# A change to a kernel

A Trainium2 kernel in raw Bass. Each change is traced through the code before it is run; then its result is given, and at the end why.

## The inputs

From the reference program:

~~~python
D_MODEL = 1024
BATCH = 1
SEQ = 256
DEPTH = 2
GRID_W = 64
CTX_LEN = 256
N_MIXERS = 2
N_A_LAYERS = (DEPTH + 1) // 2
N_B_LAYERS = DEPTH // 2
D_FF = 2816
N_MOD = 9
EPS = 1e-6
ROPE_BASE = 10000.0
Q_BLOCK = 128
NEG_INF = -1e30
A_HEADS = 8
A_HEAD_DIM = 64
A_V_DIM = 2 * A_HEAD_DIM
A_QKV_COLS = 3 * A_HEADS * A_V_DIM
A_WIDTH = A_HEADS * A_V_DIM
B_Q_HEADS = 16
B_KV_HEADS = 4
B_HEAD_DIM = 64
B_GROUP = B_Q_HEADS // B_KV_HEADS
B_QKV_COLS = (B_Q_HEADS + 2 * B_KV_HEADS) * B_HEAD_DIM
B_WIDTH = B_Q_HEADS * B_HEAD_DIM
WINDOW = 128
BAND_BLOCK = 128
N_BRANCH = 4
A_HEADS_2 = 4
A_HEAD_DIM_2 = 128
A_WIDTH_2 = A_HEADS_2 * A_HEAD_DIM_2
IDX_HEADS = 4
IDX_DIM = 64
TOPK_MAX = 256
CB_WIDTH = 512
CB_CONV = 31
CC_WIDTH = 512
CC_CONV = 3
SB_HEADS = 4
SB_HEAD_DIM = 128
SB_WIDTH = SB_HEADS * SB_HEAD_DIM
FFN_CONV = 3
ROPE_THETA = 500000.0
ROT_FRACTION_DIV = 4
BLOCK_Q = 128
NORM_EPS = 1e-6
N_IN = sum(SPLIT_SIZES)
_drawn_inputs = setup_inputs
def setup_inputs(seed=0):
    out = dict(first_inputs(seed))
    for name, value in second_inputs(seed + 1).items():
        if name != "x":
            out[name + "_2"] = value
    return out
def setup_inputs(seed=0):
    import zlib
    import numpy as np
    out = dict(_drawn_inputs(seed))
    spreads = {}
    factors = {'b_q_gain': 6.836,
     'b_k_gain': 6.495,
     'b_sink': 8.0,
     'g_qa_2': 7.305,
     'g_ka_2': 6.951,
     'g_kidx_2': 3.006,
     'cb_conv_b_2': 2.858,
     'cb_ln_b_2': 5.791}
    for name, (base, spread) in spreads.items():
        noise = np.random.default_rng([zlib.crc32(name.encode()), seed]).standard_normal(out[name].shape)
        drawn = base * np.exp(spread * noise) if base else spread * noise
        out[name] = __import__('jax').numpy.asarray(drawn.astype(out[name].dtype))
    for name, factor in factors.items():
        out[name] = (out[name] * factor).astype(out[name].dtype)
    return out
~~~

## The kernel

This version passes the check below. Parts that the changes do not touch are left out, as marked.

~~~python
import math
from collections import Counter
import numpy as np
import concourse.bass as bass
from concourse import mybir
from concourse.alu_op_type import AluOpType as ALU
F32 = mybir.dt.float32
F32R = mybir.dt.float32r
I32 = mybir.dt.int32
ACT = mybir.ActivationFunctionType
AX = mybir.AxisListType.X
P = 128
D = 1024
KC = D // P
SEQ = 256
CTX = 256
BOTH = SEQ + CTX
DEPTH = 2
D_FF = 2816
PARTS = (slice(0, SEQ), slice(SEQ, BOTH))
# ... lines 21 to 23 left out
MODC = N_MOD * KC
# ... lines 25 to 30 left out
HD = 64
# ... lines 32 to 39 left out
RING = 3
# ... lines 41 to 135 left out
class Unit:
    def __init__(self, run, j):
        self.run, self.j, self.at = run, j, run.first + j
        self.t0 = run.t0 + j
        self.slot = self.t0 % RING
        self.low = self.t0 % RAWS
        self.count = self.t0 + 1
        self.out = run.f0 + j + 1
def build(nc, x_t, vecs, consts, positions, cond_rows, ada_first, ada_t, pre_wi, pre_wo, post_wi, post_wo, a_w_qkv, a_w_o, b_w_qkv, b_w_o,
# ... lines 145 to 157 left out
    units, psum_users, program, ada_units, chunks = [], [], [], [], []
    class Stage:
        def __init__(self, kind, run=None, N=SEQ, h=None, name=None, l=None, gate=None, gain=None, waits=(), x=None, ready=None,
                     after=None, mod=None, layer=None, which=None, wi=None, wo=None, dim=None, dest=None, ch0=0, rot=None, cos=None,
# ... lines 162 to 170 left out
            self.gate, self.gain, self.waits, self.ready, self.after, self.mod = gate, gain, waits, ready, after, mod
# ... lines 172 to 182 left out
    def add(run, filler=()):
        run.t0 = len(units)
        units.extend((run, j) for j in range(run.n))
# ... lines 186 to 196 left out
    def ada(which):
# ... lines 198 to 202 left out
        s.steps = []
# ... lines 204 to 215 left out
        return s.takes(ada_done=run.n, ada_rows=2 * len(which), ada_turned=len(which), mods_summed=len(which),
                       mods_ready=sum(w in (1, 2, 4, 7, 8) for w in which))
# ... lines 218 to 220 left out
        s.steps = [(w, c) for w in which for c in range(KC)]
        chunks.extend((layer, w * KC + c) for w, c in s.steps)
        return s.takes(dot_done=2 * len(s.steps), mods_kept=len(which), mods_ready=sum(w in (1, 2, 4, 7, 8) for w in which))
    def share_of(filler, i, n):
        todo = [(a, k) for a in filler for k in range(len(a.steps))]
# ... lines 226 to 230 left out
        s.parts = PARTS if after is not None and N == BOTH else (slice(0, N),)
# ... lines 232 to 235 left out
    def norm(N, after, mod=None, gain=None, before="ffn_in"):
        st = statistics(N, after) if after is not None else None
        s = Stage("norm", N=N, after=after, mod=mod, gain=gain, next=before)
        s.parts, s.st = PARTS if N == BOTH else (slice(0, N),), st
        n = KC * len(s.parts)
        s.takes(h_lo=n, h_hi_act=n)
        s.takes(**(dict(h_scaled=n) if mod is None else dict(scaled_ready=n, h_modulated=n)))
        if after is not None:
            after.next = s
        s.h = ("h_lo", s.b["h_lo"], s)
        norms.append(s.h)
        return s
# ... lines 248 to 268 left out
    def plan_layer0():
# ... lines 270 to 272 left out
        norm(BOTH, None, mod=(0, 0))
        x = ffn(BOTH, pre_wi[0], pre_wo[0], (0, 2), fills=([(0, range(2, 4))], [(0, range(4, 5))], [(0, range(5, 8))], []))
        norm(BOTH, x, mod=(0, 1), before="heads")
# ... lines 276 to 280 left out
        s = Stage("diff", waits=[("head_done", dk.b["head_done"] + 4), ("psum_read_act", dv.run.f0 + 4)])
# ... lines 282 to 286 left out
        norm(BOTH, x, mod=(0, 2))
# ... lines 288 to 290 left out
        norm(BOTH, x, mod=(1, 0))
        x = ffn(BOTH, pre_wi[1], pre_wo[1], (1, 2), fills=([(1, range(5, 7))], [], [(1, range(7, 9))], []))
        norm(BOTH, x, mod=(1, 1), before="heads")
# ... lines 294 to 304 left out
        norm(SEQ, x, mod=(1, 2))
# ... lines 306 to 308 left out
        counts.update(angle_step=4 * 8 + 3, angle_done=4)
        return x
    def plan_second(l, x):
        w = w_in[l]
        nt = SEQ // P
        norm(SEQ, x, gain=f"g_mix{l}", before="glu")
# ... lines 315 to 357 left out
        t = Stage("stick", waits=[("s_out", a.b["s_out"] + HEADS2), (oc_gates.run.free, oc_gates.run.f0 + 4)],
# ... lines 359 to 366 left out
        n = Stage("layernorm", l=l, waits=[("od_out", t.b["od_out"] + HEADS2), ("conv_steps", g.b["conv_steps"] + CB_TAPS),
# ... lines 368 to 380 left out
        norm(SEQ, x, gain=f"g_ffn{l}", before="conv_in")
# ... lines 382 to 410 left out
    h_hi, h_lo = place("h_hi", (KC, BOTH), dt=F32R), place("h_lo", (KC, BOTH), dt=F32R)
    vec_sb, con_sb = place("vec_sb", (N_VEC,)), place("con_sb", (N_CON,))
    mod_sb = [place(f"mod_sb{i}", (MODC, 2)) for i in range(DEPTH)]
# ... lines 414 to 443 left out
    sq, rstd, scaled = tmp("sq", 0, (4, BOTH)), tmp("rstd", 8, (BOTH,)), tmp("scaled", 10, (2, BOTH))
# ... lines 445 to 448 left out
    full = tmp("full", 14, (RING, BOTH))
# ... lines 450 to 466 left out
    pm = nc.alloc_psum_tensor("pm", [P, 2, 512], F32)
# ... lines 468 to 476 left out
    def con(name):
        if name in ANGLES:
            return angles[:, ANGLES.index(name), :]
        o, w = CON[name]
        return con_sb[:, o:o + w]
    landed_sem = [nc.alloc_semaphore(f"raw_landed{i}") for i in range(RAWS)]
    chunk_landed = [nc.alloc_semaphore(f"chunk_landed{i}") for i in range(2)]
    S = {name: nc.alloc_semaphore(name) for name in counts}
# ... lines 485 to 525 left out
        return dict(h=(h_hi, h_lo), act=(act_hi, act_lo), **branch)[s.x or "h"]
# ... lines 527 to 534 left out
    with block:
        @block.sync
        def _(sp):
# ... lines 538 to 540 left out
            for kind, n in loads:
                if kind == "chunk":
                    layer, at_f = chunks[n]
                    if n >= 2:
                        sp.wait_ge(S["dot_done"], 2 * n - 2)
                    sp.dma_start(chunk_w[n % 2], ada_t[layer][at_f * P:(at_f + 1) * P, :]).then_inc(chunk_landed[n % 2], 16)
# ... lines 547 to 557 left out
                whole, landing, _ = raw_of(kind, n)
# ... lines 559 to 568 left out
        def _(pe):
# ... lines 570 to 604 left out
            def square_sums(st, p):
# ... lines 606 to 610 left out
                pe.matmul(pm[:, 0, tok], con("ones"), square_sum[:, tok], start=True, stop=True).then_inc(S["square_summed"], 1)
            def opening(s, x):
                norm = s.opens
                name, count, _ = norm.h
                u, v = Unit(s.run, 0), Unit(s.run, 1)
                if s.N == BOTH:
                    between = (KC - 2, norm.st, 1) if norm.st is not None else None
                    open_unit(u)
                    part(u, x, PARTS[0], (name, count), between)
                    open_unit(v)
                    part(v, x, PARTS[0])
                    part(u, x, PARTS[1], (name, count + KC)).then_inc(unit_done, 1)
                    part(v, x, PARTS[1]).then_inc(unit_done, 1)
                    return
                if norm.deferred is not None:
                    open_unit(u)
                    part(u, x, PARTS[0], (name, count)).then_inc(unit_done, 1)
                    open_unit(v)
                    part(v, x, PARTS[0], None, (1, norm.st, 1)).then_inc(unit_done, 1)
# ... lines 630 to 632 left out
                rounded = norm.b["h_hi_act"]
# ... lines 634 to 641 left out
                for k in range(KC):
                    pe.wait_ge(S["h_hi_act"], rounded + k + 1)
# ... lines 644 to 651 left out
            def ending(s, x):
                u, v = Unit(s.run, s.run.n - 2), Unit(s.run, s.run.n - 1)
# ... lines 654 to 659 left out
            def apart(u, x, p, st=None):
                for m in range(u.run.cols // P):
                    for k in range(u.run.kc):
                        last = products(u, x, PARTS[p], k, m, ps[u.slot][:, p, m * SEQ:(m + 1) * SEQ])
# ... lines 664 to 686 left out
            def ada_step(s, k):
                kind, j, bank_i, before = s.steps[k]
# ... lines 689 to 698 left out
                                         start=j % 2 == 0, stop=j % 2 == 1)
                    last.then_inc(S["ada_done"], 1)
                    return
                for c in range(KC):
                    last = pe.matmul(o[:, 2 * c:2 * c + 2], rows[:, c * P:(c + 1) * P], con("fold"), start=True, stop=True)
                last.then_inc(S["ada_turned"], 1)
# ... lines 705 to 714 stand in the diff
                waits_of(pe, s)
                if s.opens is not None:
                    opening(s, x)
                    start = 2
                if s.next is not None and len(s.next.parts) == 2:
                    end -= 2
                if s.x == "act" and s.N == SEQ:
                    shared_last(s, x, ready)
                    start = 2
                for j in range(start, end):
                    dense(Unit(s.run, j), s.N, x, ready)
# ... lines 726 to 732 stand in the diff
                    open_unit(u)
                    for k in range(last):
                        if u.j == 0:
                            pe.wait_ge(S[ready[0]], ready[1] + k + 1)
                        products(u, x, PARTS[0], k, 0)
                pe.wait_ge(S[ready[0]], ready[1] + last + 1)
                for u in two:
                    products(u, x, PARTS[0], last, 0).then_inc(unit_done, 1)
            def heads(s):
# ... lines 742 to 744 left out
                if s.opens is not None:
                    opening(s, (h_hi, h_lo))
                for j in range(run.n):
                    if s.opens is None or j >= 2:
                        dense(Unit(run, j), N, (h_hi, h_lo), ready)
                    if j:
                        head_products(s, j - 1)
                    elif s.tail:
                        head_products(s.tail, s.tail.run.n - 1)
            def head_products(s, i):
# ... lines 755 to 757 left out
                if s.dim:
# ... lines 759 to 763 left out
                    ones = con("blocks" if s.dim == HD else "ones")
                    for m in range(nm):
                        last = pe.matmul(pm[:, m, 0:N], ones, sq[:, two + m, 0:N], start=True, stop=True)
# ... lines 767 to 770 left out
                for m in range(nm):
                    last = pe.matmul(ps[Unit(run, i).slot][:, 0, m * SEQ:(m + 1) * SEQ], rot_gain[:, s.i % 2, :] if s.gain else con(s.rot),
                                     kept[:, two + m, 0:SEQ], start=True, stop=True)
                last.then_inc(S["head_rotated"], 1)
            def values(s):
                run = s.run
                for j in range(run.n):
                    u = Unit(run, j)
                    open_unit(u)
                    for i in range(s.tiles):
                        o = ps[u.slot][:, i // 2, (i % 2) * run.cols:(i % 2 + 1) * run.cols]
                        tok = slice(i * P, (i + 1) * P)
                        for k in range(KC):
                            hi, lo = weights(w_hi[u.slot], u, k, 0, run.cols), weights(w_lo[u.low], u, k, 0, run.cols)
                            pe.matmul(o, h_hi[:, k, tok], hi, start=k == 0, stop=False)
                            pe.matmul(o, h_hi[:, k, tok], lo, start=False, stop=False)
                            last = pe.matmul(o, h_lo[:, k, tok], hi, start=False, stop=k == KC - 1)
# ... lines 788 to 794 left out
            def diff(s):
# ... lines 796 to 808 left out
                def turn(i):
# ... lines 810 to 813 left out
                    for k in range(n):
                        last = pe.transpose(bank[4][:, k * P:(k + 1) * P], attn[:, i % 2, k * P:(k + 1) * P], con("ident"))
                    last.then_inc(S["attn_turned"], 1)
                def weigh(i):
# ... lines 818 to 822 left out
                    for n, k in enumerate(tiles):
                        last = pe.matmul(pm[:, h % 2, qt * P:(qt + 1) * P], v_lat[:, k, h * P:(h + 1) * P],
# ... lines 825 to 827 left out
                def head_out(i):
                    h, step = divmod(i - 7, 4)
                    if step == 0 and 0 <= h < A_HEADS:
                        pe.wait_ge(S["out_squares"], b["out_squares"] + h + 1)
                        pe.matmul(pm[:, h % 2, :], con("ones"), qk[:, KC + h, :], start=True, stop=True).then_inc(S["out_sums"], 1)
# ... lines 833 to 844 left out
            def soft(s):
# ... lines 846 to 854 left out
                def turn(i):
# ... lines 856 to 890 left out
            def pairs(s):
# ... lines 892 to 906 left out
                def turn(i):
# ... lines 908 to 969 left out
            def cc(s):
# ... lines 971 to 979 left out
            def stick(s):
# ... lines 981 to 989 left out
                def sums(h):
# ... lines 991 to 995 left out
                    pe.matmul(o[:, 0:SEQ], con("suffix"), m[:, 0:SEQ], start=True, stop=False)
                    pe.matmul(o[:, 0:SEQ], con("ones"), m[:, SEQ:], start=False, stop=True)
                    pe.matmul(o[:, SEQ:], con("suffix"), m[:, SEQ:], start=True, stop=True).then_inc(S["z_sums"], 1)
                def weigh(h):
# ... lines 1000 to 1002 left out
                    for k in range(2):
                        last = pe.matmul(pm[:, h % 2, 0:SEQ], values_of("sv", k, slice(h * P, (h + 1) * P)),
# ... lines 1005 to 1026 left out
            def column_sums(s):
                waits_of(pe, s)
                for c in range(4):
                    last = pe.matmul(pm[:, 0, 0:SEQ], con("ones"), cb_sum[:, c, :], start=c == 0, stop=c == 3)
                last.then_inc(S["ln_sum"], 1)
            def column_squares(s):
                for c in range(4):
                    pe.wait_ge(S["ln_sq"], s.b["ln_sq"] + c + 1)
                    last = pe.matmul(pm[:, 1, 0:SEQ], con("ones"), ln_t[:, c, :], start=c == 0, stop=c == 3)
# ... lines 1036 to 1039 left out
            todo = dict(ada=ada, ffn_in=dense_run, proj=dense_run, heads=heads, values=values, diff=diff, soft=soft, pairs=pairs,
                        iw=iw, glu=dense_run, cc=cc, plain=plain, gates=gates, stick=stick,
                        branch=branch_out, conv_in=dense_run)
            for s in stages:
                if s.kind in todo:
                    todo[s.kind](s)
        @block.scalar
        def _(act):
            LOG_EXP = "natural_log_exp_and_others"
            def rsqrt(o, mean_square, log_signal, log_count, signal):
                nc.scalar.activation(o, mean_square, ACT.Ln, bias=con("eps")).then_inc(S[log_signal], 1)
                act.wait_ge(S[log_signal], log_count)
                nc.scalar.activation(o, o, ACT.Exp, scale=-0.5).then_inc(S[signal], 1)
            def split(u):
                if u is None:
                    return
                n = u.run.kc * u.run.cols
                whole, landing, count = raw_of("unit", u.t0)
                act.wait_ge(landing, count)
                if u.t0 >= RING:
                    act.wait_ge(unit_done, u.count - RING)
                nc.scalar.copy(w_hi[u.slot][:, 0:n], whole[:, 0:n]).then_inc(hi_ready, 1)
            def split_ahead(u):
                split(next_split(u))
# ... lines 1064 to 1071 left out
                last.then_inc(S[s.run.free], 1)
            def ada(s):
                for kind, j, bank_i, _ in s.steps:
                    if kind == "row" and j % 2:
                        i, half = divmod(j // 2, 2)
                        act.wait_ge(S["ada_done"], j + 1)
                        if half == 0 and i:
# ... lines 1079 to 1085 stand in the diff
            def squares(st, chunks, tok, name, count):
                b = st.b["square_added"]
                for c in chunks:
                    act.wait_ge(S[name], count)
                    if c >= 4:
                        act.wait_ge(S["square_added"], b + c - 3)
                    nc.scalar.activation(sq[:, c % 4, tok], xs[:, c, tok], ACT.Square, scale=D ** -0.5).then_inc(S["squares_ready"], 1)
            def deviations(st, p):
                tok = st.parts[p]
                act.wait_ge(S["square_summed"], st.b["square_summed"] + p + 1)
                rsqrt(rstd[:, tok], pm[:, 0, tok], "log_ready", st.b["log_ready"] + p + 1, "rstd_ready")
            def statistics(s):
                if s.after is not None:
# ... lines 1099 to 1102 left out
                for c in range(KC):
                    if c >= 4:
                        act.wait_ge(S["square_added"], b + c - 3)
                    nc.scalar.activation(sq[:, c % 4, :], xs[:, c, :], ACT.Square, scale=D ** -0.5).then_inc(S["squares_ready"], 1)
                deviations(s, 0)
            def mods_known(s):
                if s.mod is not None:
                    act.wait_ge(S["mods_summed"], s.b["mods_summed"])
                    if s.b["mods_kept"]:
                        act.wait_ge(S["mods_kept"], s.b["mods_kept"])
                    act.wait_ge(S["mods_ready"], s.b["mods_ready"])
            def rounded(s, p, c):
                tok, at_c = s.parts[p], p * KC + c
                if s.mod is None:
                    act.wait_ge(S["h_scaled"], s.b["h_scaled"] + at_c + 1)
                    nc.scalar.copy(h_hi[:, c, tok], full[:, c % RING, tok]).then_inc(S["h_hi_act"], 1)
                    return
                layer, which = s.mod
                shift = mod_sb[layer][:, 3 * which * KC + c, p:p + 1]
# ... lines 1122 to 1127 stand in the diff
                                     scale=scale).then_inc(S["h_modulated"], 1)
            def next_table(s):
                if s.next in ("ffn_in", "conv_in"):
                    nc.scalar.preload_act_table(ACT.Silu)
                elif s.next == "glu":
                    nc.scalar.preload_act_table(ACT.Sigmoid)
            def norm(s):
                if s.after is not None:
                    return
                mods_known(s)
# ... lines 1138 to 1143 stand in the diff
                if norm is None:
                    sweep(act, run, split_ahead)
                    return
                st, per = norm.st, run.cols // P
                two = len(norm.parts) == 2
                whole = slice(0, s.N)
                for j in range(run.n - 1 if two else run.n):
                    split_ahead(Unit(run, j))
# ... lines 1152 to 1163 left out
                squares(st, u, PARTS[0], "lat_kept", st.b["lat_kept"] + 1)
                squares(st, v, PARTS[0], "lat_kept", st.b["lat_kept"] + 2)
                deviations(st, 0)
                mods_known(norm)
                for c in range(KC):
                    rounded(norm, 0, c)
                    if c == KC // 2:
                        squares(st, u, PARTS[1], run.free, run.f0 + run.n - 1)
                squares(st, v, PARTS[1], run.free, run.f0 + run.n)
                split_ahead(Unit(run, run.n - 1))
# ... lines 1174 to 1179 left out
            def ffn_in(s):
                N, b, run = s.N, s.b, s.run
                def silu(u):
# ... lines 1183 to 1186 left out
                    if u.j >= RING:
                        act.wait_ge(S["act_lo"], u.j + (b["act_lo"] + 1 - RING))
                    nc.scalar.activation(sil[:, u.j % RING, 0:N], ps[u.slot][:, 0, 0:N],
# ... lines 1190 to 1193 left out
            def heads(s):
# ... lines 1195 to 1198 left out
                for j in range(run.n):
                    u = Unit(run, j)
# ... lines 1201 to 1207 left out
                    if s.dim:
                        act.wait_ge(S["head_kept"], b["head_kept"] + j + 1)
                        nc.scalar.activation(sq[:, two, 0:N], kept[:, two, 0:N], ACT.Square,
                                             scale=s.dim ** -0.5).then_inc(S["head_squares"], 1)
# ... lines 1212 to 1216 left out
                    elif s.tail:
# ... lines 1218 to 1221 left out
            def deviation(s, i):
# ... lines 1223 to 1228 left out
                rsqrt(hr[:, 0:nm, 0:N], pm[:, 0:nm, 0:N], "head_log", b["head_log"] + i + 1, "head_rstd")
            def values(s):
                run = s.run
                for j in range(run.n):
                    u = Unit(run, j)
# ... lines 1234 to 1247 left out
            def diff(s):
# ... lines 1249 to 1257 left out
                def keep(h):
                    act.wait_ge(S["out_head"], b["out_head"] + h + 1)
                    nc.scalar.copy(qk[:, h, :], pm[:, h % 2, :]).then_inc(S["out_kept"], 1)
                def head_out(i):
                    h, step = divmod(i - 6, 4)
                    if step == 0 and 0 <= h < A_HEADS:
                        act.wait_ge(S["out_kept"], b["out_kept"] + h + 1)
                        nc.scalar.activation(qk[:, KC + h, :], qk[:, h, :], ACT.Square, scale=P ** -0.5).then_inc(S["out_squares"], 1)
# ... lines 1266 to 1269 left out
                for i in range(NI):
# ... lines 1271 to 1274 left out
                    for c in range(2):
                        r = 2 * (i % 2) + c
                        nc.scalar.activation(probs[:, r, 0:n], bank[r][:, 0:n], ACT.Exp, bias=stats[:, 16 + r:17 + r],
                                             scale=HD ** -0.5, accum_out=stats[:, 20 + r:21 + r]).then_inc(S["probs_ready"], 1)
# ... lines 1279 to 1323 left out
            def pairs(s):
# ... lines 1325 to 1329 left out
                for i in range(n):
# ... lines 1331 to 1334 left out
                    for side in range(2):
                        nc.scalar.activation(probs[:, r + side, :], ps[i % 2][:, side, :], ACT.Exp, bias=stats[:, 12 + r + side:13 + r + side],
                                             scale=HD ** -0.5, accum_out=stats[:, 20 + r + side:21 + r + side]).then_inc(S["s_probs"], 1)
# ... lines 1338 to 1348 left out
            def index_relu(s, q):
                b = s.b
                act.wait_ge(S["idx_scores"], b["idx_scores"] + q + 1)
                for pair in range(2):
                    nc.scalar.activation(rels[q][:, 2 * pair:2 * pair + 2, :], pm[:, :, pair * SEQ:(pair + 1) * SEQ], ACT.Relu,
                                         scale=(HD * HEADS2) ** -0.5).then_inc(S["idx_relu"], 1)
            def glu(s):
                b = s.b
                def gate(u):
                    split_ahead(u)
                    act.wait_ge(unit_done, u.count)
                    if u.j >= RING:
                        act.wait_ge(S[s.run.free], u.out - RING)
                    nc.scalar.activation(sil[:, u.j % RING, 0:SEQ], ps[u.slot][:, 1, 0:SEQ], ACT.Sigmoid).then_inc(S["glu_sig"], 1)
                sweep(act, s.run, gate)
            def cc(s):
                b = s.b
                def first(u):
# ... lines 1367 to 1373 left out
                    nc.scalar.copy(sil[:, u.j % RING, 0:SEQ], ps[u.slot][:, 0, 0:SEQ]).then_inc(S["cc_gate"], 1)
# ... lines 1375 to 1380 left out
            def plain(s):
                sel = s.select
                act.wait_ge(S["iw_turned"], sel.b["iw_turned"] + 1)
                nc.scalar.copy(iw_sb, pm[:, 1, 0:2 * HEADS2].rearrange("p (t h) -> p t h", t=2)).then_inc(S["iw_kept"], 1)
# ... lines 1385 to 1391 left out
            def stick(s):
                b = s.b
                def kept(h):
# ... lines 1395 to 1398 left out
                    nc.scalar.activation(z_s[:, r, :], bank[r], ACT.Copy, scale=P ** -0.5).then_inc(S["z_kept"], 1)
# ... lines 1400 to 1451 left out
            def column_squares(s):
                for c in range(4):
                    act.wait_ge(S["ln_mid"], s.b["ln_mid"] + c + 1)
                    nc.scalar.activation(ln_t[:, c, :], cb_sum[:, c, :], ACT.Square,
                                         scale=512 ** -0.5).then_inc(S["ln_sq"], 1)
# ... lines 1457 to 1461 left out
            def activated(s):
                b = s.b
                for c in range(4):
                    act.wait_ge(S["ln_out"], b["ln_out"] + c + 1)
                    nc.scalar.activation(cb_sum[:, c, :], cb_sum[:, c, :], ACT.Silu, bias=vec(f"ln_b{s.l}", c),
                                         scale=vec(f"ln_g{s.l}", c)).then_inc(S["ln_act"], 1)
# ... lines 1468 to 1482 left out
            def merged_hi(s, j):
                for c in (2 * j, 2 * j + 1):
                    act.wait_ge(S["merged"], s.ready[1] + j + 1)
                    nc.scalar.copy(h_hi[:, c, 0:SEQ], merged[:, c, :]).then_inc(S["m_hi"], 1)
# ... lines 1487 to 1497 left out
            def conv_in(s):
                b, run = s.b, s.run
                def keep(u):
                    split_ahead(u)
                    act.wait_ge(unit_done, u.count)
                    if u.j >= RING:
                        act.wait_ge(S["act_lo"], u.j + (b["act_lo"] + 1 - RING))
# ... lines 1505 to 1509 left out
            todo = dict(ada=ada, statistics=statistics, norm=norm, ffn_in=ffn_in, heads=heads, values=values, diff=diff, soft=soft, pairs=pairs,
                        iw=iw, glu=glu, cc=cc, plain=plain, stick=stick, gates=gates,
                        conv_in=conv_in, proj=proj, branch=branch_splits)
# ... lines 1513 to 1520 left out
        def _(dve):
            def split(u):
                if u is None:
                    return
                n = u.run.kc * u.run.cols
                dve.wait_ge(hi_ready, u.count)
                whole, _, _ = raw_of("unit", u.t0)
                nc.vector.tensor_tensor(w_lo[u.low][:, 0:n], whole[:, 0:n], w_hi[u.slot][:, 0:n].bitcast(F32),
                                        ALU.subtract).then_inc(lo_ready, 1)
            def split_ahead(u):
                split(next_split(u))
# ... lines 1532 to 1557 left out
            def adjust(one, which):
                if which % 3 == 1:
                    nc.vector.tensor_scalar(one, one, 1.0, None, ALU.add).then_inc(S["mods_ready"], 1)
                elif which in (2, 8):
                    nc.vector.tensor_scalar(one, one, 0.5, None, ALU.mult).then_inc(S["mods_ready"], 1)
            def ada(s):
                dve.wait_ge(vec_landed, 16)
                for i, which in enumerate(s.which):
                    part = slice(which * KC, (which + 1) * KC)
                    one = mod_sb[0][:, part, :]
                    dve.wait_ge(S["ada_turned"], i + 1)
                    nc.vector.tensor_tensor(one, ADA_BANKS[s.steps[5 * i + 4][2]][:, 0:2 * KC].rearrange("p (c s) -> p c s", s=2),
                                            vec("ada_b0")[:, part].unsqueeze(2).broadcast_to([P, KC, 2]),
                                            ALU.add).then_inc(S["mods_summed"], 1)
                    if which in (1, 2, 4, 7, 8):
                        dve.wait_ge(S["mods_summed"], i + 1)
                    adjust(one, which)
            def dots(s, k):
                which, c = s.steps[k]
                n, b = s.first + k, s.b
                at_f = which * KC + c
# ... lines 1579 to 1581 left out
                for st in range(2):
                    if n:
                        dve.wait_ge(S["dot_done"], 2 * n + st - 1)
                    nc.vector.scalar_tensor_tensor(dot_t[st], chunk_w[n % 2], 1.0, cond_all[:, st, :], ALU.mult, ALU.mult,
                                                         accum_out=mod_sb[s.layer][:, at_f, st:st + 1]).then_inc(S["dot_done"], 1)
                if c < KC - 1:
                    return
                at_w = s.which.index(which)
                part = slice(which * KC, (which + 1) * KC)
                one = mod_sb[s.layer][:, part, :]
                dve.wait_ge(S["dot_done"], 2 * n + 2)
                nc.vector.tensor_tensor(one, one, vec(f"ada_b{s.layer}")[:, part].unsqueeze(2).broadcast_to([P, KC, 2]),
                                        ALU.add).then_inc(S["mods_kept"], 1)
                if which in (1, 2, 4, 7, 8):
                    dve.wait_ge(S["mods_kept"], b["mods_kept"] + at_w + 1)
                adjust(one, which)
# ... lines 1598 to 1609 left out
            def statistics(s):
                if s.after is None:
                    add_squares(s, range(KC), slice(0, s.N), 0)
            def scale(s, p, c):
                tok, at_c = s.parts[p], p * KC + c
                if s.mod is None:
                    if c >= RING:
                        dve.wait_ge(S["h_lo"], s.b["h_lo"] + at_c - RING + 1)
                    nc.vector.scalar_tensor_tensor(full[:, c % RING, tok], xs[:, c, tok], vec(s.gain, c), rstd[:, tok],
                                                   ALU.mult, ALU.mult).then_inc(S["h_scaled"], 1)
# ... lines 1620 to 1625 stand in the diff
                dve.wait_ge(S["h_hi_act"], s.b["h_hi_act"] + at_c + 1)
                if s.mod is not None:
                    dve.wait_ge(S["h_modulated"], s.b["h_modulated"] + at_c + 1)
                nc.vector.tensor_tensor(h_lo[:, c, tok], full[:, c % RING, tok], h_hi[:, c, tok].bitcast(F32),
                                        ALU.subtract).then_inc(S["h_lo"], 1)
            def norm(s):
                if s.after is not None:
# ... lines 1633 to 1646 stand in the diff
                if s.gate is not None:
                    if s.b["mods_kept"]:
                        dve.wait_ge(S["mods_kept"], s.b["mods_kept"] - sum(len(a.which) for a in s.filler or ()))
                    dve.wait_ge(S["mods_ready"], s.b["mods_ready"] - sum(w in (1, 2, 4, 7, 8) for a in s.filler or () for w in a.which))
                def add_on(u, toks):
                    if s.gate is None:
                        xc = xs[:, u.j * per:(u.j + 1) * per, 0:SEQ]
                        return nc.vector.tensor_tensor(xc, ps[u.slot][:, 0:per, 0:SEQ], xc, ALU.add)
                    layer, which = s.gate
                    for m in range(per):
                        c = u.j * per + m
                        for tok in toks:
                            st = tok.start // SEQ
                            o = ps[u.slot][:, m, tok] if len(toks) == s.N // SEQ else ps[u.slot][:, st, m * SEQ:(m + 1) * SEQ]
                            last = nc.vector.scalar_tensor_tensor(xs[:, c, tok], o,
                                                                  mod_sb[layer][:, which * KC + c, st:st + 1], xs[:, c, tok],
                                                                  ALU.mult, ALU.add)
                    return last
                def whole(u):
                    dve.wait_ge(unit_done, u.count)
                    add_on(u, PARTS[:s.N // SEQ]).then_inc(S[run.free], 1)
# ... lines 1668 to 1670 left out
                two = norm is not None and len(norm.parts) == 2
                for j in range(run.n - (2 if two else 1 if norm is not None else 0)):
                    u = Unit(run, j)
# ... lines 1674 to 1679 left out
                st, last = norm.st, Unit(run, run.n - 1)
                if not two:
# ... lines 1682 to 1686 left out
                    for c in range(KC + 2):
                        if c < KC:
                            scale(norm, 0, c)
                        if c >= 2:
                            remainder(norm, 0, c - 2)
                    return
                u, lat, ctx = Unit(run, run.n - 2), PARTS[:1], PARTS[1:]
# ... lines 1694 to 1699 left out
                add_squares(st, range(KC - 2 * per, KC), PARTS[0], KC - 2 * per)
                dve.wait_ge(S["rstd_ready"], st.b["rstd_ready"] + 1)
                turn_u, turn_last = (1, 5) if per == 1 else (2, 7)
                for c in range(KC + 2):
                    if c < KC:
                        scale(norm, 0, c)
                    if c >= 2:
                        remainder(norm, 0, c - 2)
# ... lines 1708 to 1713 left out
                add_squares(st, range(KC - 2 * per, KC), PARTS[1], KC)
# ... lines 1715 to 1717 left out
            def contexts(norm, start, end):
                if start == 0:
                    dve.wait_ge(S["rstd_ready"], norm.st.b["rstd_ready"] + 2)
                for c in range(start, end):
                    if c < KC:
                        scale(norm, 1, c)
                    if c >= 2:
                        remainder(norm, 1, c - 2)
            def ffn_in(s):
                N, b, run = s.N, s.b, s.run
                def gated(u):
                    split_ahead(u)
                    if s.filler and u.j == 0:
                        dve.wait_ge(S["h_lo"], s.h[1] + KC * len(s.h[2].parts))
                    fill(s, u.j, run.n)
                    r = u.j % RING
# ... lines 1734 to 1738 left out
                    if s.angles is not None:
                        if u.j == 0:
                            dve.wait_ge(S["h_lo"], s.h[1] + KC * len(s.h[2].parts))
                        angle_steps(u.j)
                sweep(dve, run, gated)
            def heads(s):
# ... lines 1745 to 1749 left out
                if s.gain:
                    nc.vector.tensor_scalar(rot_gain[:, s.i % 2, :], con(s.rot), vec(s.gain), None, ALU.mult).then_inc(S["head_tables"], 1)
# ... lines 1752 to 1792 left out
            def diff(s):
                b = s.b
                lam = vec("lambda").rearrange("p (a d) -> p a d", a=4)
                steps = [b["lam_step"]]
                def step(ins):
                    steps[0] += 1
                    ins.then_inc(S["lam_step"], 1)
                    dve.wait_ge(S["lam_step"], steps[0])
# ... lines 1801 to 1831 left out
                def head_out(i):
                    h, step = divmod(i - 9, 4)
                    if step == 0 and 0 <= h < A_HEADS:
# ... lines 1835 to 1838 left out
                        nc.vector.tensor_copy(h_hi[:, h, :], qk[:, h, :]).then_inc(S["out_hi"], 1)
# ... lines 1840 to 1856 left out
            def angle_steps(j):
                turn = 2 * math.pi
                parts = [6.28125, 0.0019350051879882812]
# ... lines 1860 to 1952 left out
            def pairs(s):
                b, n = s.b, B_Q_HEADS // 2 * 2
                less_sink = stats[:, 32:32 + B_Q_HEADS]
                nc.vector.tensor_copy(ident_r, con("ident")).then_inc(S["s_tables"], 1)
                nc.vector.tensor_copy(band_r, con("band")).then_inc(S["s_tables"], 1)
# ... lines 1958 to 2067 left out
            def glu(s):
# ... lines 2069 to 2093 left out
            def cc(s):
# ... lines 2095 to 2108 left out
            def stick(s):
# ... lines 2110 to 2162 left out
            def centred(s):
# ... lines 2164 to 2166 left out
                nc.vector.tensor_scalar(mean, pm[:, 0, 0:SEQ], 1.0 / 512, None, ALU.mult).then_inc(S["ln_mean"], 1)
# ... lines 2168 to 2174 left out
            def gates(s):
                if s.behind is not None:
                    return
                for j in range(s.run.n):
                    split_ahead(Unit(s.run, j))
# ... lines 2180 to 2182 left out
            def branch_out(s):
# ... lines 2184 to 2194 left out
                if s.next is not None:
                    merged_lo(s.next, s.run.n - 1)
                    split_ahead(Unit(s.run, s.run.n - 1))
            def conv_in(s):
                b, l, run = s.b, s.l, s.run
                dve.wait_ge(S["h_lo"], s.h[1] + KC * len(s.h[2].parts))
# ... lines 2201 to 2203 left out
                def taps(u):
                    split_ahead(u)
                    r = u.j % RING
# ... lines 2207 to 2223 left out
            todo = dict(ada=ada, statistics=statistics, norm=norm, ffn_in=ffn_in, proj=proj, heads=heads, diff=diff, soft=soft, pairs=pairs,
                        select=select, glu=glu, cc=cc, stick=stick, branch=branch_out, conv_in=conv_in, values=splits_only,
                        iw=iw, plain=splits_only, gates=gates)
            nc.vector.memset(cond, 0.0).then_inc(cond_cleared, 1)
            for s in stages:
                if s.kind in todo:
                    todo[s.kind](s)
        @block.gpsimd
# ... lines 2232 to 2237 stand in the diff
                    pool.wait_ge(S["act_hi"], u.j + (b["act_hi"] + 1))
                    o, hi = (t[:, bass.ds(u.j, 1), 0:N].rearrange("p c n -> p (c n)") for t in (act_lo, act_hi))
                    rest(o, sil[:, u.j % RING, 0:N], hi, "act_lo")
                sweep(pool, s.run, lows)
            def diff(s):
                for h in range(A_HEADS):
                    pool.wait_ge(S["out_hi"], s.b["out_hi"] + h + 1)
                    rest(h_lo[:, h, :], qk[:, h, :], h_hi[:, h, :], "out_ready")
# ... lines 2246 to 2262 left out
            def glu(s):
# ... lines 2264 to 2270 left out
            def cc(s):
# ... lines 2272 to 2277 left out
                for c in range(4):
# ... lines 2279 to 2284 left out
                    rest(lo, cc_sum[:, c, :], hi, "cc_out")
            def layernorm(s):
                for c in range(4):
                    pool.wait_ge(S["ln_hi"], s.b["ln_hi"] + c + 1)
                    hi, lo = (t[:, c, :] for t in branch["ob"])
                    rest(lo, cb_sum[:, c, :], hi, "ob_out")
            def stick(s):
# ... lines 2292 to 2296 left out
                for pair in range(0, HEADS2, 2):
                    for h in (pair, pair + 1):
                        pool.wait_ge(S["z_soft"], b["z_soft"] + h + 1)
                        if h >= 2:
                            pool.wait_ge(S["z_sums"], b["z_sums"] + h - 1)
                        mask(z_m[:, h % 2, :], z_l[:, h % 2, :], 0.0, "z_soft_m")
# ... lines 2303 to 2309 stand in the diff
INS = ["ffn_pre_wi", "ffn_pre_wo", "ffn_post_wi", "ffn_post_wo", "a_w_qkv", "a_w_o", "b_w_qkv", "b_w_o",
       "w_in_2", "w_oa_2", "w_ob_2", "w_oc_2", "w_od_2", "w_merge_2", "w_ffn_gate_2", "w_ffn_up_2", "w_ffn_down_2"]
def lay_out(inputs):
    arr = {k: np.asarray(v) for k, v in inputs.items()}
    x_t = np.concatenate([arr["x"][0].T, arr["ctx"][0].T], axis=1)
    vecs = np.zeros((P, N_VEC), np.float32)
    def put(name, a):
# ... lines 2317 to 2363 left out
~~~

## The check

Each version is built for the chip and then run in the instruction-level simulator with its race detector on. The run must end, and the outputs must be finite and agree with the reference within bounds. A version can fail by a data race, a semaphore race, a deadlock, NaN or inf, wrong values, a read of memory that it has not written, or a refusal by the build. The simulator fills memory that was never written with NaN and refuses most reads of bytes that still belong to an earlier tile.

## Change 1, to the kernel above

~~~diff
--- before.py
+++ after.py
@@ -705,10 +705,18 @@
             def ada(s):
                 pe.wait_ge(cond_ready, 1)
                 pe.wait_ge(early_landed, 16)
+                keep_awake(28)
                 for k in range(len(s.steps)):
                     ada_step(s, k)
                     if k == 2:
                         square_sums(s.first, 0)
+                    elif s.steps[k][0] == "turn":
+                        keep_awake(10 if k + 1 == len(s.steps) else 2)
+                    else:
+                        keep_awake(2 if s.steps[k + 1][0] == "turn" else 5)
+            def keep_awake(n):
+                for _ in range(n):
+                    pe.matmul(pm[:, 1, 0:P], con("ones"), con("ones"), start=True, stop=True)
             def dense_run(s):
                 ready = s.h if s.ready is None else s.ready
                 x, start, end = x_of(s), 0, s.run.n
@@ -726,7 +734,9 @@
                 if end < s.run.n:
                     ending(s, x)
                 elif s.next is not None:
+                    keep_awake(8)
                     square_sums(s.next.st, 0)
+                    keep_awake(10)
             def shared_last(s, x, ready):
                 two, last = (Unit(s.run, 0), Unit(s.run, 1)), s.run.kc - 1
                 for u in two:
@@ -1079,7 +1089,6 @@
                             act.wait_ge(S["ada_turned"], i)
                         nc.scalar.copy(rows[:, half * ADA_COLS:(half + 1) * ADA_COLS], ADA_BANKS[bank_i]).then_inc(S["ada_rows"], 1)
                 split(Unit(*units[0]))
-                split(Unit(*units[1]))
             def all_conditions():
                 act.wait_ge(cond_landed, 16)
                 nc.scalar.activation(cond_all, cond_all, ACT.Silu).then_inc(cond_all_ready, 1)
@@ -1122,6 +1131,8 @@
                 scale = mod_sb[layer][:, (3 * which + 1) * KC + c, p:p + 1]
                 act.wait_ge(S["scaled_ready"], s.b["scaled_ready"] + at_c + 1)
                 nc.scalar.activation(h_hi[:, c, tok], scaled[:, c % 2, tok], ACT.Identity, bias=shift, scale=scale).then_inc(S["h_hi_act"], 1)
+                if s.after is None and p == 0:
+                    return
                 if c >= RING:
                     act.wait_ge(S["h_lo"], s.b["h_lo"] + at_c - RING + 1)
                 nc.scalar.activation(full[:, c % RING, tok], scaled[:, c % 2, tok], ACT.Identity, bias=shift,
@@ -1138,6 +1149,8 @@
                 for p in range(len(s.parts)):
                     for c in range(KC):
                         rounded(s, p, c)
+                    if p == 0:
+                        split(Unit(*units[1]))
                 next_table(s)
             def proj(s):
                 run, norm = s.run, s.next
@@ -1620,6 +1633,8 @@
                     return
                 if c >= 2:
                     dve.wait_ge(S["h_modulated"], s.b["h_modulated"] + at_c - 1)
+                    if s.after is None and not p:
+                        dve.wait_ge(S["h_hi_act"], s.b["h_hi_act"] + c - 1)
                 nc.vector.tensor_tensor(scaled[:, c % 2, tok], xs[:, c, tok], rstd[:, tok], ALU.mult).then_inc(S["scaled_ready"], 1)
             def remainder(s, p, c):
                 tok, at_c = s.parts[p], p * KC + c
@@ -1633,14 +1648,31 @@
                     return
                 dve.wait_ge(x_landed, 16)
                 dve.wait_ge(S["rstd_ready"], s.b["rstd_ready"])
-                for p in range(len(s.parts)):
-                    for c in range(KC + 2):
-                        if c < KC:
-                            scale(s, p, c)
-                        if p == 0 and c in (1, 4):
-                            split(Unit(*units[c // 4]))
-                        if c >= 2:
-                            remainder(s, p, c - 2)
+                for c in range(KC):
+                    scale(s, 0, c)
+                    if c == 1:
+                        split(Unit(*units[0]))
+                    if c:
+                        modulated(s, c - 1)
+                modulated(s, KC - 1)
+                split(Unit(*units[1]))
+                dve.wait_ge(S["h_lo"], s.b["h_lo"] + KC)
+                for c in range(KC + 2):
+                    if c < KC:
+                        scale(s, 1, c)
+                    if c >= 2:
+                        remainder(s, 1, c - 2)
+            def modulated(s, c):
+                layer, which = s.mod
+                if c >= RING:
+                    dve.wait_ge(S["h_lo"], s.b["h_lo"] + c - RING + 1)
+                if not c:
+                    dve.wait_ge(S["mods_summed"], s.b["mods_summed"])
+                    dve.wait_ge(S["mods_ready"], s.b["mods_ready"])
+                dve.wait_ge(S["scaled_ready"], s.b["scaled_ready"] + c + 1)
+                nc.vector.tensor_scalar(full[:, c % RING, PARTS[0]], scaled[:, c % 2, PARTS[0]],
+                                        mod_sb[layer][:, (3 * which + 1) * KC + c, 0:1],
+                                        mod_sb[layer][:, 3 * which * KC + c, 0:1], ALU.mult, ALU.add).then_inc(S["h_modulated"], 1)
             def proj(s):
                 run, norm = s.run, s.next
                 per = run.cols // P
@@ -2232,6 +2264,13 @@
         def _(pool):
             def rest(o, whole, hi, signal):
                 nc.gpsimd.tensor_tensor(o, whole, hi.bitcast(F32), ALU.subtract).then_inc(S[signal], 1)
+            def norm(s):
+                if s.after is not None:
+                    return
+                for c in range(KC):
+                    pool.wait_ge(S["h_hi_act"], s.b["h_hi_act"] + c + 1)
+                    pool.wait_ge(S["h_modulated"], s.b["h_modulated"] + c + 1)
+                    rest(h_lo[:, c, PARTS[0]], full[:, c % RING, PARTS[0]], h_hi[:, c, PARTS[0]], "h_lo")
             def act_lows(s):
                 N, b = s.N, s.b
                 def lows(u):
@@ -2303,7 +2342,7 @@
                     for h in (pair, pair + 1):
                         pool.wait_ge(S["z_arg"], b["z_arg"] + h + 1)
                         mask(z_e[:, h % 2, :], z_e[:, h % 2, :], NEG, "z_arg_m")
-            todo = dict(ffn_in=act_lows, conv_in=act_lows, diff=diff, glu=glu, cc=cc, stick=stick, layernorm=layernorm)
+            todo = dict(norm=norm, ffn_in=act_lows, conv_in=act_lows, diff=diff, glu=glu, cc=cc, stick=stick, layernorm=layernorm)
             for s in stages:
                 if s.kind in todo:
                     todo[s.kind](s)
~~~

### Trace

1. Hunks in order.
 - PE `ada`: adds `keep_awake` matmuls into `pm[:, 1, 0:P]` from `con("ones")`.
 - PE `dense_run`: 8 and 10 such matmuls around `square_sums(s.next.st, 0)`.
 - ACT `ada`: drops `split(Unit(*units[1]))`.
 - ACT `rounded`: for the first norm, part 0, returns after `h_hi`; no `full` write, no `h_modulated`.
 - ACT `norm`: the unit 1 split returns after part 0.
 - DVE `scale`: an extra wait on `h_hi_act`.
 - DVE `norm`: part 0 becomes scale plus `modulated`, part 1 keeps `scale`/`remainder`; new `modulated` writes `full` and increments `h_modulated`.
 - Pool: new `norm` writes `h_lo` part 0, increments `h_lo`; entry in `todo`.

2. Scope. `s.after is None` holds only for `norm(BOTH, None, mod=(0, 0))`; every other printed norm passes `x`. Its `s.b` bases are called 0 below. Parts are columns 0:256 and 256:512, KC = 8, RING = 3.

3. Totals. `takes(h_lo=n, h_hi_act=n)` and `h_modulated=n` with n = 16. h_hi_act: ACT 8 + 8. h_modulated: DVE 8, then ACT 8. h_lo: Pool 8, then DVE 8. scaled_ready: DVE 16. The later bases therefore stay right.

4. DVE part 0 by hand.
 - c=0: scale 0 into `scaled` slot 0.
 - c=1: scale 1 into slot 1; split unit 0; modulated 0, with waits on mods and scaled_ready ≥ 1, into `full` slot 0.
 - c=2: waits h_modulated ≥ 1 and h_hi_act ≥ 1, rewrites slot 0; modulated 1.
 - c=4: waits h_modulated ≥ 3, h_hi_act ≥ 3; modulated 3 waits h_lo ≥ 1 and reuses `full` slot 0.
 - c=7: waits 6 and 6; modulated 6 waits h_lo ≥ 4.
 - modulated 7 waits h_lo ≥ 5 and reuses slot 1, held by chunk 4, which is the fifth h_lo.
 Does slot c%2 lose data still to be read by ACT? Chunk c-2 is count c-1 on `h_hi_act`, exactly the added wait. The DVE reader of that chunk is covered by `h_modulated`.

5. Could part 0 lock up? DVE c=2 needs ACT's rounded 0, which needs scaled_ready 1 and the mods, all produced earlier on DVE. modulated 3 needs Pool's chunk 0, which needs h_hi_act 1 and h_modulated 1, both met. DVE's `split(units[0])` needs hi_ready 1; ACT issues that at the end of its `ada`, a split kept there. DVE's `split(units[1])` needs hi_ready 2; ACT issues it after rounded 7 of part 0, which needs scaled_ready 8, already sent by then. DVE's wait on h_lo ≥ 8 needs h_hi_act 8 and h_modulated 8, both issued before. No cycle.

6. Split order. ACT still copies unit 0, then unit 1, then later units by `split_ahead`, so `hi_ready` counts stay in order; DVE keeps the same order for `lo_ready`. PE opens v only after `part(u, x, PARTS[0], ...)`, which needs just unit 0 and part 0's h_lo. The delayed second split blocks nothing that feeds it.

7. Two engines incrementing one semaphore: can a wait be met by the wrong one? `h_lo`: DVE waits `s.b["h_lo"] + KC` before anything of part 1, so its increments follow all eight of Pool's. `h_modulated`: ACT's first increment follows scaled_ready ≥ 9, which DVE sends after that h_lo wait, and Pool's eighth h_lo followed h_modulated 8. Both sequences are ordered across the handover.

8. Part 1. scale(1, 0) and scale(1, 1) write columns 256:512, disjoint from part 0. scale(1, 2) waits h_modulated ≥ 9, ACT's chunk 0; ACT does the `h_hi` read of the chunk before the `full` read, and the Trainium skill calls the ScalarE queue strict FIFO. ACT's `full` write at c=3 waits h_lo ≥ 9, DVE's remainder 0. The added `scale` wait is skipped because p is 1.

9. Removed waits. ACT's part 0 no longer waits on h_lo, but it no longer writes `full` there; its `h_hi` chunk slots are written once. The mods seen by the new DVE reader: `modulated(0)` waits mods_summed and mods_ready, the same counts as ACT's `mods_known`; `mods_kept` has base 0 before any filler. If `full` shares bytes with `rows` or similar (placement left out), the write follows mods_summed, which follows ada_turned.

10. Operands. `tensor_scalar` has two `[P, 1]` fp32 pointers from `mod_sb`, legal on VectorE with a shared dtype. Pool's operands `full`, `h_hi`, `h_lo` are all SBUF, so the ban on GpSimd in PSUM does not bite; `rest` already writes `h_lo[:, h, :]` in `diff`. Two roundings in `modulated` against ACT's fused one shift `full` by an fp32 rounding; the remainder is taken from that `full`, so the sum stays accurate.

11. Does PE see finished operands? `part` waits `h_lo`; Pool's increment follows its waits on `h_hi_act` and `h_modulated`, so both halves are in place. Later writers of `full`: ACT in part 1 waits h_lo ≥ 9, which implies Pool's reads are over.

12. `keep_awake` in `dense_run`. Bank `pm[:, 1]` is separate from `pm[:, 0]`, which `square_sums` fills and ACT reads, so start=True clears no bits there. Earlier readers of bank 1 (heads' `hr`, `idx_relu`, `iw_sb`, head outputs among them) feed the operands of the projection just computed, whose waits on its inputs come before. Later users of bank 1 write from PE first, in program order. Each matmul is 128 fp32 columns with start and stop, within a bank, and its values are never consumed.

13. `keep_awake` in `ada`. `s.steps[k + 1]` at the last k? `s.steps[5 * i + 4]` is a turn, so the last step takes the first `elif` and never indexes past the end. At k=2 only `square_sums` runs. Is `con("ones")` loaded before the 28 matmuls? The wait `early_landed` precedes them, and the constants this function is seen to need are `ones` and `fold`; the DMA itself is left out. Is bank 1 among `ADA_BANKS`? That definition is left out. If it were, ACT's row copies or DVE's turn reads could collide with these matmuls; no printed line says so.

14. The new handoffs close on both sides. The riskiest new access is the `keep_awake` write to `pm[:, 1]` during `ada`, whose neighbour `ADA_BANKS` is unseen; among printed accesses it is `scaled[:, c % 2]` rewritten under ACT's reader, closed by `dve.wait_ge(S["h_hi_act"], s.b["h_hi_act"] + c - 1)`. The forecast is a pass, with a data race on bank 1 as the residual risk.

Verdict before the run: it passes the check (chance of passing: 78 in 100).

### Result

The version passed the check. It also gave the right result on a Trainium2 chip.

## Why change 1 passed

A near version failed with a data race:

~~~text
RaceCondition: Single-core race (core 0)
READ(scaled_107) without proper synchronization with prior op WRITE(scaled_107) which is DVE instruction #13, but this READ is only synchronized with DVE instructions through #12.
Prior Instruction I-24112 : DVE TensorTensor wait:S[rstd_ready]>=1 out=[dt.float32@scaled_107_set:[[1024, 128], [1, 256]]] in=[dt.float32@xs_63_set:[[4096, 128], [1, 256]], dt.float32@rstd_106_set:[[512, 128], [1, 256]]] op=AluOpType.mult  update:S[scaled_ready]++1
[cut]
~~~

From that version to this one:

~~~diff
--- before.py
+++ after.py
@@ -1668,5 +1668,7 @@
                     dve.wait_ge(S["h_lo"], s.b["h_lo"] + c - RING + 1)
                 if not c:
+                    dve.wait_ge(S["mods_summed"], s.b["mods_summed"])
                     dve.wait_ge(S["mods_ready"], s.b["mods_ready"])
+                dve.wait_ge(S["scaled_ready"], s.b["scaled_ready"] + c + 1)
                 nc.vector.tensor_scalar(full[:, c % RING, PARTS[0]], scaled[:, c % 2, PARTS[0]],
                                         mod_sb[layer][:, (3 * which + 1) * KC + c, 0:1],
~~~

The weak point is the move of the first norm's part 0 `full` write from ScalarE to VectorE. `scale(s, 0, c)` writes `scaled[:, c % 2, tok]` on VectorE, and `modulated` now reads it on the same engine, where program order alone does not settle a read after a write. The rule comes from the Trainium skill's Vector engine page: the DRAIN does not make a same-engine read-after-write safe. The line that keeps it right is `dve.wait_ge(S["scaled_ready"], s.b["scaled_ready"] + c + 1)`: for chunk 0 it waits for the first increment, from the very write that is read.

The near version lacks that line and the `mods_summed` wait. Its message names the prior write: a `TensorTensor` into `scaled_107` that increments `scaled_ready`, instruction #13, with the reader synchronised only through #12. The reader's text is cut, but both lines that differ stand in `modulated`, and the ScalarE reader waits on `scaled_ready` itself, so the reader is the `tensor_scalar` of `modulated(s, 0)`. The message does not test the `mods_summed` wait.

The same page says one intervening VectorE op removed the stale read, and `scale(s, 0, 1)` stands between here. Harm from the near version on a chip is therefore unproven and not run.

The trace in hindsight. The forecast was right. Step 4 quotes "scaled_ready ≥ 1" and so meets the deciding wait, but treats only the overwrite of `scaled`, not VectorE reading its own write; step 14 likewise names the overwrite guard as the close.

Step 11 is false where it says "ACT in part 1 waits h_lo ≥ 9": chunks 0 to 2 have no `h_lo` wait in `rounded`, which begins at chunk 3. They are held by `scaled_ready` ≥ 9, sent after VectorE's `h_lo` ≥ 8, and use columns 256:512.

Step 9's base 0 for `mods_kept`, step 12's order of earlier bank readers and step 13's `ADA_BANKS` and `ones` rested on left-out lines; the passing run shows no fault from them.

To carry over. When work moves onto the VectorE that also produces its input, check that a wait or an explicit drain between the two covers the producer's write, as the wait for its own increment does here.
